# A change to a kernel

A Trainium2 kernel in raw Bass. Each change is traced through the code before it is run; then its result is given, and at the end why.

## The inputs

From the reference program:

~~~python
D_MODEL = 1024
BATCH = 1
SEQ = 512
DEPTH = 1
RMS_EPS = 1e-6
NEG_INF = -1e30
S5_WIDTH = D_MODEL // 2
S5_GROUP = 16
S5_GROUPS = S5_WIDTH // S5_GROUP
S5_STATE = 64
N_Q_HEADS = 16
N_KV_HEADS = 4
HEAD_DIM = 64
Q_PER_KV = N_Q_HEADS // N_KV_HEADS
WINDOW = 128
ATTN_BLOCK = 128
N_BUCKETS = 32
MAX_DISTANCE = 128
PEER_HEADS = 8
PEER_KEY_DIM = 128
N_SUB_KEYS = 128
N_EXPERTS = N_SUB_KEYS * N_SUB_KEYS
PEER_TOPK = 16
PEER_TOKEN_BLOCK = 128
Q_WIDTH = N_Q_HEADS * HEAD_DIM
KV_WIDTH = N_KV_HEADS * HEAD_DIM
GATE_WIDTH = 2 * D_MODEL
IN_WIDTH = S5_WIDTH + Q_WIDTH + 2 * KV_WIDTH + GATE_WIDTH
DEPTH_2 = 2
A_HEADS = 4
A_QK_DIM = 64
A_V_DIM = 2 * A_QK_DIM
B_Q_HEADS = 8
B_KV_HEADS = 2
B_HEAD_DIM = 64
BAND_BLOCK = 128
C_HEADS = 4
C_Q_RANK = 384
C_KV_RANK = 256
C_NOPE_DIM = 128
C_ROPE_DIM = 64
C_V_DIM = 128
ROPE_THETA = 10000.0
Q_BLOCK = 128
MIX_WIDTH = 512
N_BRANCH = 3
D_FF = 2816
EPS = 1e-6
NEG_INF_2 = -1e30
A_QK_COLS = A_HEADS * 2 * A_QK_DIM
def setup_inputs(seed=0):
    out = dict(first_inputs(seed))
    for name, value in second_inputs(seed + 1).items():
        if name != "x":
            out[name + "_2"] = value
    return out
def setup_inputs(seed=0):
    import zlib
    import numpy as np
    out = dict(_drawn_inputs(seed))
    spreads = {}
    factors = {'ln1_g': 7.16,
     'b_gate': 8.0,
     's5_lambda_re': 8.0,
     's5_log_step': 2.674,
     's5_b_re': 3.605,
     's5_b_im': 3.636,
     's5_c_re': 3.603,
     's5_c_im': 3.57,
     'q_norm_g': 8.0,
     'k_norm_g': 8.0,
     'rel_bias_table': 5.329,
     'attn_sinks': 8.0,
     'ln2_g': 8.0,
     'peer_w_query': 2.982,
     'peer_sub_keys': 2.987,
     'peer_u': 3.305,
     'peer_v': 2.954,
     'b_gate_2': 8.0,
     'b_sinks_2': 25.291,
     'c_q_norm_2': 8.0,
     'c_kv_norm_2': 8.0,
     'a_subln_2': 4.993,
     'ffn2_norm_2': 4.389}
    for name, (base, spread) in spreads.items():
        noise = np.random.default_rng([zlib.crc32(name.encode()), seed]).standard_normal(out[name].shape)
        drawn = base * np.exp(spread * noise) if base else spread * noise
        out[name] = __import__('jax').numpy.asarray(drawn.astype(out[name].dtype))
    for name, factor in factors.items():
        out[name] = (out[name] * factor).astype(out[name].dtype)
    return out
~~~

## The kernel

This version passes the check below. Parts that the changes do not touch are left out, as marked.

~~~python
from contextlib import ExitStack
import numpy as np
import concourse.bass as bass
from concourse import mybir
F32 = mybir.dt.float32
F32R = mybir.dt.float32r
U32 = mybir.dt.uint32
ALU = mybir.AluOpType
ACT = mybir.ActivationFunctionType
AX = mybir.AxisListType
P = 128
T = 512
D = 1024
KD = D // P
# ... lines 15 to 22 left out
STEPS = T // LAG
HEADS1, KV1 = 16, 4
PEER_H, TOPK, SUBK = 8, 16, 128
PICKS = PEER_H * TOPK
FF = 22
AH, BH = 4, 8
C_SCALE = 192.0 ** -0.5
RING = 4
RAWS = 2
WINDOW = 2 * TOPK
# ... lines 33 to 56 left out
        self.tile0, self.chunk0, self.chunks, self.share = tile0, chunk0, chunks, share
# ... lines 58 to 76 left out
AT_1, TILES_1, CHUNKS_1 = places(STAGES_1, 0)
PEER_OUT = CHUNKS_1
CHUNKS_1 += KD
AT_L, TILES_L, CHUNKS_L = places(STAGES_L, 0)
# ... lines 81 to 88 left out
        self.sem, self.before, self.per = sem, before, per
    def at(self, n, l, extra=0):
        if l is None:
            return n + extra
        if l is END:
            return self.before + DEPTH * self.per + n + extra
        return l * self.per + (self.before + n) + extra
# ... lines 96 to 99 left out
def build(nc, d):
    ctx = ExitStack()
    with ctx:
        base = (nc.sbuf_base + 511) // 512 * 512
        top = [base]
        def at(name, shape, dt, offset):
            return nc.alloc_sbuf_tensor_at(name, shape, dt, offset=offset)
# ... lines 107 to 112 left out
        xh = sb("xh", [P, KD, T], F32R)
        xl = sb("xl", [P, KD, T], F32R)
        raw = sb("raw", [P, RAWS, KD * P])
        wh = sb("wh", [P, RING, KD * P], F32R)
        wl = sb("wl", [P, RING, KD * P], F32R)
# ... lines 118 to 228 left out
        qp = a("qp", [P, PEER_H, T])
        kept = a("kept", [P, D])
        sc = a("sc", [P, 2, 4, SUBK])
# ... lines 232 to 243 left out
        token_rms = a("token_rms", [P, NB])
        token_scale = a("token_scale", [P, NB])
        expert = a("expert", [P, NB * PICKS], U32)
        pgate = a("pgate", [P, NB * PICKS])
# ... lines 248 to 265 left out
        psum = ctx.enter_context(nc.psum_tensor("bank", [P, 8 * T], F32))
        bank = [psum[:, i * T:(i + 1) * T] for i in range(8)]
        duo = [psum[:, 2 * i * T:2 * (i + 1) * T] for i in (0, 1)]
        summing = psum[:, 6 * T:8 * T]
        score, turn, total = bank[4:6], bank[6], bank[7]
        def sig(name, before, per):
            return Signal(ctx.enter_context(nc.semaphore(name)), before, per)
        def sem(name):
            return ctx.enter_context(nc.semaphore(name))
        w_loaded = [sem(f"w_loaded{i}") for i in range(RAWS)]
        w_hi = sig("w_hi", 0, 2 * FFN_HI + sum(AT_L[s].tiles for s in HI_STAGES))
        w_split = sig("w_split", TILES_1, TILES_L)
        product = sig("product", TILES_1, done_in_layer(TILES_L))
        acc_read = [sig(f"acc_read{b}", bank_before(b), bank_per_layer(b)) for b in range(4)]
# ... lines 280 to 284 left out
        total_read = sig("total_read", 2 + 8, 3 + 4 + 4 + 4)
# ... lines 286 to 297 left out
        score_read = sig("score_read", 32 + 20, 32 + 32)
# ... lines 299 to 302 left out
        turn_read = sig("turn_read", 1 + 2 + 32, 1 + 1 + 64)
# ... lines 304 to 329 left out
        s5_lags = sem("s5_lags")
        s5_lag_read = sem("s5_lag_read")
        s5_lagged = sem("s5_lagged")
        s5_in = sem("s5_in")
        s5_in_read = sem("s5_in_read")
        s5_state = sem("s5_state")
        s5_c_powers = sem("s5_c_powers")
        s5_out = sem("s5_out")
        s5_gelu = sem("s5_gelu")
# ... lines 339 to 344 stand in the diff
        p_gate = sem("p_gate")
        high_written = sig("high_written", 2, 2 * RING)
        x_half_read = sem("x_half_read")
        fetched = {r: sem(f"fetched_{r}") for r in FIRST_ROWS}
        keys_turned = sig("keys_turned", 0, 1)
        keys_folded = sig("keys_folded", 0, 1)
        p_dot = sem("p_dot")
        p_diag = sem("p_diag")
# ... lines 353 to 359 left out
        def chunk_bank(at_, j):
            c = at_.chunk0 + j
            return c % 4, c // 4
        def whole_at(at_, j, l, extra=0):
            if at_.share > 1:
                return product.sem, product.at(done(at_.tile0, l) + j + 1, l, extra)
            return product.sem, product.at(done(at_.tile0 + at_.first[j] + len(at_.chunks[j]), l), l, extra)
        def read_at(at_, j, l, extra=0):
            b, k = chunk_bank(at_, j)
            return acc_read[b].sem, acc_read[b].at(k + 1, l, extra)
# ... lines 370 to 373 left out
        SUB_KEY_PARTS = [(0, 0, 1), (0, 1, 1), (0, 2, 2), (0, 4, 4)] + [(tc, h0, 4) for tc in range(1, NB) for h0 in (0, 4)]
# ... lines 375 to 378 left out
        BATCH_A, BANKS_A = [[0], [1], [2], [3]], [score[0], score[1], turn, total]
        BATCH_C, BANKS_C = [[0, 1, 2], [3, 4]], [total, turn]
# ... lines 381 to 404 left out
            def next(self, key, k=1):
                self.n[key] = self.n.get(key, 0) + k
                return self.n[key]
# ... lines 408 to 415 left out
        def _(sp):
# ... lines 417 to 420 left out
            def load(n, l, source, nblk, extra=0):
                glob = n if l is None else TILES_1 + n
                slot = glob % RAWS
                if l is not None or n >= RAWS:
                    sp.wait_ge(w_split.sem, w_split.at(n + 1 - RAWS, l, extra))
                sp.dma_start(raw[:, slot, 0:nblk * P], source).then_inc(w_loaded[slot], 16)
# ... lines 427 to 448 left out
            sp.wait_ge(*read_at(AT_1["br_s"], 7, None))
# ... lines 450 to 499 left out
        def _(gp):
# ... lines 501 to 512 left out
            def split(n, l, nblk, extra=0, turns=0, behind_fetch=0):
                glob = n if l is None else TILES_1 + n
                slot, rslot = glob % RING, glob % RAWS
                w = nblk * P
                if l is not None or n >= RING:
                    gp.wait_ge(product.sem, product.at(done(n + 1 - RING, l), l, extra))
# ... lines 519 to 530 left out
                low_half(slot, rslot, w).then_inc(w_split.sem, 1)
# ... lines 532 to 534 left out
            def fetch(n):
# ... lines 536 to 539 left out
                if row_of[n] == "raw":
                    gp.wait_ge(w_split.sem, w_split.at(TILES_1, None))
# ... lines 542 to 545 left out
                elif row_of[n] in ("w1", "w3"):
                    gp.wait_ge(product.sem, product.at(TILES_1 - 2, None))
                elif row_of[n] == "w0":
                    gp.wait_ge(product.sem, product.at(TILES_1, None))
# ... lines 550 to 556 left out
                split(AT_1["query"].tile0 + j, None, KD)
# ... lines 558 to 560 left out
                split(AT_1["query"].tile0 + j, None, KD, behind_fetch=j - 5)
# ... lines 562 to 564 left out
            with gp.Fori(0, DEPTH) as l:
                def rest(tile, hi, nblk, extra=0):
                    slot, rslot = (TILES_1 + tile) % RING, (TILES_1 + tile) % RAWS
                    w = nblk * P
                    gp.wait_ge(w_hi.sem, w_hi.at(hi + 1, l, extra))
                    low_half(slot, rslot, w).then_inc(w_split.sem, 1)
# ... lines 571 to 592 left out
        def _(pe):
            def linear(at_, j, l, operand, ready=None, extra=(0, 0), share=(0, 1)):
                b, k_use = chunk_bank(at_, j)
                if share[0] == 0 and (l is not None or k_use > 0):
                    pe.wait_ge(acc_read[b].sem, acc_read[b].at(k_use, l, extra[1]))
                last = at_.chunks[j][-1][1] - 1
                for n, (k0, k1) in enumerate(at_.chunks[j]):
                    tile = at_.tile0 + at_.first[j] + n
                    slot = (tile if l is None else TILES_1 + tile) % RING
                    if share[0] == 0:
                        pe.wait_ge(w_split.sem, w_split.at(tile + 1, l, extra[0]))
                    step = (k1 - k0) // share[1] if share[1] > 1 else k1 - k0
                    for k in range(k0 + share[0] * step, k0 + (share[0] + 1) * step):
                        if ready and j == 0:
                            signal, first = ready
                            pe.wait_ge(signal.sem, signal.at(first + k + 1, l))
                        c = slice((at_.block(j) + k - k0) * P, (at_.block(j) + k - k0 + 1) * P)
                        ah, al = operand(k)
                        pe.matmul(bank[b][:], wh[:, slot, c], ah, start=k == 0, stop=False)
                        pe.matmul(bank[b][:], wh[:, slot, c], al, start=False, stop=False)
                        mm = pe.matmul(bank[b][:], wl[:, slot, c], ah, start=False, stop=k == last)
                    if share[0] == share[1] - 1:
                        mm.then_inc(product.sem, 1)
            def first_two(at_, l, ready):
                for j in range(2):
                    b, k_use = chunk_bank(at_, j)
                    if l is not None or k_use > 0:
                        pe.wait_ge(acc_read[b].sem, acc_read[b].at(k_use, l))
                pe.wait_ge(w_split.sem, w_split.at(at_.tile0 + 2, l))
                for k in range(KD):
                    pe.wait_ge(ready[0].sem, ready[0].at(ready[1] + k + 1, l))
                    c = slice(k * P, (k + 1) * P)
                    for j in range(2):
                        b, _k = chunk_bank(at_, j)
                        slot = (at_.tile0 + j if l is None else TILES_1 + at_.tile0 + j) % RING
# ... lines 628 to 630 left out
                        if k == KD - 1:
                            mm.then_inc(product.sem, 1)
            def normed(k):
# ... lines 634 to 639 left out
            def wait_total(l):
                n = use.next("total")
                if l is not None or n > 1:
                    pe.wait_ge(total_read.sem, total_read.at(n - 1, l))
            def wait_turn(l):
                n = use.next("turn")
                if l is not None or n > 1:
                    pe.wait_ge(turn_read.sem, turn_read.at(n - 1, l))
# ... lines 648 to 656 left out
            def sum_squares(l):
# ... lines 658 to 660 left out
                pe.matmul(total[:], ones[:], square_sum, start=True, stop=True).then_inc(summed.sem, 1)
# ... lines 662 to 680 left out
            def value_linear(at_, j0, l, operand):
# ... lines 682 to 686 left out
                for n in range(n_tiles):
                    tile = at_.tile0 + first + n
                    slot = (TILES_1 + tile) % RING
                    pe.wait_ge(w_split.sem, w_split.at(tile + 1, l))
                    for m in range(per_tile):
# ... lines 692 to 694 left out
                        for tb in range(NB):
                            b, k_use = chunk_bank(at_, j0 + tb)
                            if k == 0:
                                pe.wait_ge(acc_read[b].sem, acc_read[b].at(k_use, l))
# ... lines 699 to 702 left out
                    mm.then_inc(product.sem, 1)
# ... lines 704 to 708 left out
            def values(n, l, src, at_, j0):
                for f in range(n):
                    pe.wait_ge(*read_at(at_, j0 + f, l))
# ... lines 712 to 714 left out
            ready = normed_ready()
# ... lines 716 to 720 left out
            pe.matmul(turn[0:HEADS1, 0:3 * P], tabs[:, 0:HEADS1], tabs[:, HEADS1:], start=True, stop=True).then_inc(turned.sem, 1)
# ... lines 722 to 748 left out
            def steps_out(half):
# ... lines 750 to 756 left out
                for t in range(8 * half, 8 * half + 8):
                    cols = slice(t % 8 * STEPS, (t % 8 + 1) * STEPS)
# ... lines 759 to 767 left out
            for i, (stage, jj) in enumerate(BESIDE_S5):
                linear(AT_1[stage], jj, None, normed)
                if i in TURN_AFTER:
                    n = 2 * TURN_AFTER.index(i)
                    if n == 0:
                        pe.wait_ge(s5_powers, 1)
                        pe.wait_ge(turn_read.sem, turn_read.at(1, None))
                        pe.wait_ge(total_read.sem, total_read.at(1, None))
# ... lines 776 to 797 left out
            ready = operand_ready(4)
# ... lines 799 to 801 left out
            ready = operand_ready(4)
# ... lines 803 to 815 left out
            def values_pair_1(i):
# ... lines 817 to 819 left out
                pe.wait_ge(turn_read.sem, turn_read.at(3 + i + 2, None))
                for n in range(2):
                    qb = 2 * g + n
                    nk = min(qb + 1, 2)
                    for b in range(nk):
                        k = 2 * n + 2 - nk + b
                        for m in range(2):
                            r = 64 * m
                            mm = pe.matmul(total[r:r + 64, qb * P:(qb + 1) * P], v1[:, qb + 1 - nk + b, (2 * (h // 8) + m) * 64:(2 * (h // 8) + m) * 64 + 64],
# ... lines 829 to 831 left out
            for j in range(0, pairs + 6, 2):
                if j < pairs:
                    if j >= 2:
                        pe.wait_ge(score_read.sem, score_read.at(s0 + j, None))
                    h, g = item_1(j)
                    for n in range(2):
# ... lines 838 to 840 left out
                        for m in range(2):
                            r = 64 * m
                            mm = pe.matmul(score[m][:, (2 * n + 2 - nk) * P:(2 * n + 2) * P], q1[r:r + 64, h // 2, qb * P:(qb + 1) * P],
# ... lines 844 to 850 left out
                if j < pairs:
                    linear(AT_1["gate_a"], j // 4, None, normed, share=(j // 2 % 2, 2))
                if 4 <= j < pairs + 4:
                    turn_1(j - 3)
            t0 = use["total"] - 8
            for j in range(8):
                linear(AT_1["br_a"], j, None, lambda k: (q1h[:, k, :], attended_low(k)), (total_read, t0))
            ready = operand_ready(8)
            for j in range(8):
                linear(AT_1["out"], j, None, pair(mixh1, mixl1), ready)
            ready = normed_ready()
            def token_sums():
                wait_total(None)
                pe.wait_ge(sq_added.sem, KD - 1)
                for tc in range(NB):
                    mm = pe.matmul(total[:, tc:tc + 1], square_sum[:, tc * P:(tc + 1) * P], ones[:, 0:1], start=True, stop=True)
                mm.then_inc(summed.sem, 1)
            def sub_key_scores(n):
                tc, h0, heads = SUB_KEY_PARTS[n]
                for k in range(2):
                    t = pairs + 2 * n + k
                    pe.wait_ge(score_read.sem, score_read.at(t - 1, None))
                    for h in range(h0, h0 + heads):
                        c = (h % 4) * P
                        mm = pe.matmul(score[k][:, c:c + P], qp[64 * k:64 * k + 64, h, tc * P:(tc + 1) * P],
                                       sk[64 * k:64 * k + 64, h, :], start=h == h0, stop=h == h0 + heads - 1, skip_group_check=True)
                    mm.then_inc(scored.sem, 1)
# ... lines 878 to 880 left out
                    mm = pe.transpose(duo[tc % 2][:, k * P:(k + 1) * P], xn[:, k, tc * P:(tc + 1) * P], ident[:])
                mm.then_inc(x_turned, 1)
            def turn_back(tc):
                pe.wait_ge(p_kept, tc + 1)
                for k in range(KD):
                    if tc == NB - 1 and k == KD // 2:
                        mm.then_inc(p_turn, 1)
                        pe.wait_ge(p_kept, NB + 1)
# ... lines 889 to 900 stand in the diff
            linear(query, 2, None, normed, share=(1, 2))
            linear(query, 3, None, normed)
            linear(query, 4, None, normed, share=(0, 2))
            pe.wait_ge(*read_at(query, 2, None))
            pe.wait_ge(*read_at(query, 3, None))
            sub_key_scores(2)
            linear(query, 4, None, normed, share=(1, 2))
            linear(query, 5, None, normed)
            pe.wait_ge(w_split.sem, w_split.at(query.tile0 + 8, None))
            for k in range(KD):
                if k == KD // 2:
                    pe.wait_ge(*read_at(query, 4, None))
                    pe.wait_ge(*read_at(query, 5, None))
                    token_vectors(0)
                c = slice(k * P, (k + 1) * P)
                for j in (6, 7):
                    b, k_use = chunk_bank(query, j)
                    slot = (query.tile0 + j) % RING
                    if k == 0:
                        pe.wait_ge(acc_read[b].sem, acc_read[b].at(k_use, None))
                    pe.matmul(bank[b][:], wh[:, slot, c], xh[:, k, :], start=k == 0, stop=False)
                    pe.matmul(bank[b][:], wh[:, slot, c], xl[:, k, :], start=False, stop=False)
                    mm = pe.matmul(bank[b][:], wl[:, slot, c], xh[:, k, :], start=False, stop=k == KD - 1)
                    if k == KD // 2 - 1 and j == 7:
                        mm.then_inc(x_half_read, 1)
                    if k == KD - 1:
                        mm.then_inc(product.sem, 1)
            pe.wait_ge(*read_at(query, 6, None))
            pe.wait_ge(*read_at(query, 7, None))
            sub_key_scores(3)
            token_vectors(1)
            for q in range(WINDOWS):
# ... lines 933 to 935 left out
                if q % 2 == 1 and q + 3 < WINDOWS:
                    sub_key_scores((q + 3) // 2 + 2)
# ... lines 938 to 950 left out
            with pe.Fori(0, DEPTH) as l:
                use = Counter(**ONE_AHEAD)
                def ffn(up, down):
                    ready = normed_ready()
                    at_ = AT_L[up]
                    first_two(at_, l, ready)
                    sum_squares(l)
                    for j in range(2, 4):
                        linear(at_, j, l, normed)
                    with pe.Fori(0, 10) as i:
                        for j in range(4):
                            linear(at_, j, l, normed, None, (i * 4 + 4, i + 1))
                    at_ = AT_L[down]
                    ready = operand_ready(FF)
                    for j in range(8):
                        linear(at_, j, l, pair(hh, hl), ready)
                ffn("up1", "down1")
                ready = normed_ready()
                first_two(AT_L["in_a"], l, ready)
# ... lines 970 to 975 left out
                for s in range(18):
                    if s < 16:
                        h, qb = divmod(s, NB)
                        for m in range(2):
                            if s > 0:
                                pe.wait_ge(score_read.sem, score_read.at(2 * s + m - 1, l))
# ... lines 982 to 989 left out
                    if s > 1 and s % 4 == 1:
                        h = (s - 2) // 4
                        wait_total(l)
                        pe.wait_ge(turn_read.sem, turn_read.at(t_base + 4 * h + 4, l))
# ... lines 994 to 999 left out
                pe.wait_ge(score_read.sem, score_read.at(32, l))
                pe.wait_ge(turn_read.sem, turn_read.at(use["turn"], l))
                pe.wait_ge(total_read.sem, total_read.at(use["total"], l))
# ... lines 1003 to 1019 left out
                def values_pair_b(i):
# ... lines 1021 to 1024 left out
                    pe.wait_ge(turn_read.sem, turn_read.at(t_base + i + 2, l))
# ... lines 1026 to 1032 left out
                for s in range(0, items_b + 6, 2):
                    if s < items_b:
                        if s > 1:
                            pe.wait_ge(score_read.sem, score_read.at(32 + s, l))
# ... lines 1037 to 1060 left out
                pe.wait_ge(total_read.sem, total_read.at(use["total"], l))
# ... lines 1062 to 1066 left out
                for j in range(8):
                    linear(AT_L["uq"], j, l, pair(chh, chl), (xn_ready, a0))
                    if j == 0:
                        pe.wait_ge(turn_read.sem, turn_read.at(use["turn"], l))
# ... lines 1071 to 1080 left out
                for s in range(18):
# ... lines 1082 to 1093 left out
                    if s >= 8 and s % 8 < 2:
                        h = 2 * (s // 8 - 1) + s % 8
                        wait_total(l)
                        pe.wait_ge(turn_read.sem, turn_read.at(t_base + s - 1, l))
# ... lines 1098 to 1106 left out
                ready = operand_ready(8)
# ... lines 1108 to 1113 left out
        def _(act):
# ... lines 1115 to 1119 left out
            def norm(n, l, source, ready, width, hi, beside):
# ... lines 1121 to 1132 left out
                act.wait_ge(summed.sem, summed.at(use.next("total"), l))
                inverse_root(rstd[:], total[:], width).then_inc(total_read.sem, 1)
                for k in range(n):
                    full, dst = hi(k)
                    act.wait_ge(full_ready.sem, full_ready.at(use.next("xn"), l))
                    act.activation(dst, full, ACT.Copy).then_inc(hi_ready.sem, 1)
            def high_and_square(k, l, gain, ready, warmed=True):
                act.wait_ge(*ready)
                act.activation(xh[:, k, :], x[:, k, :], ACT.Copy, scale=gain).then_inc(hi_ready.sem, 1)
# ... lines 1142 to 1150 left out
            def root(l):
                act.wait_ge(summed.sem, summed.at(use.next("total"), l))
                inverse_root(rstd[:], total[:], D).then_inc(total_read.sem, 1)
            def token_root(l):
                act.wait_ge(turned.sem, turned.at(use.next("turn"), l))
                inverse_root(v_scale, turn[:, 0:NB], D).then_inc(turn_read.sem, 1)
                act.drain()
            def read_values(at_, j0, l, scaled):
                act.wait_ge(*whole_at(at_, j0 + NB - 1, l))
                for tb in range(NB):
                    b, _k = chunk_bank(at_, j0 + tb)
                    act.activation(vt[:, tb, :], bank[b][:], ACT.Copy, scale=v_scale[:, tb:tb + 1] if scaled else 1.0).then_inc(acc_read[b].sem, 1)
            def batch(norms, banks, l, source, ready, width, hi):
# ... lines 1164 to 1172 left out
                for tiles_ in norms:
                    root = batch_work[tiles_[0]]
                    act.activation(root, root, ACT.Exp, scale=-0.5).then_inc(group_root.sem, 1)
                use.next("group", len(norms))
                for k in sum(norms, []):
                    use.next("xn")
                    act.wait_ge(full_ready.sem, full_ready.at(use.next("full"), l))
                    act.activation(hi(k), source(k), ACT.Copy).then_inc(hi_ready.sem, 1)
# ... lines 1181 to 1184 left out
            def copy_turn(dst, l, src=None):
                act.wait_ge(turned.sem, turned.at(use.next("turn"), l))
                act.activation(dst, turn[:] if src is None else src, ACT.Copy).then_inc(turn_read.sem, 1)
            def gate(at_, j, l, dst, bias):
                act.wait_ge(*whole_at(at_, j, l))
                b, _k = chunk_bank(at_, j)
                act.activation(dst, bank[b][:], ACT.Tanh, bias=bias, scale=0.5).then_inc(acc_read[b].sem, 1)
            def scan_step():
                act.wait_ge(c1_loaded, 16)
                act.activation(s5v("step"), c1[:, 32:48], ACT.Exp).then_inc(s5_act, 1)
            def scan_decay():
                act.wait_ge(s5_sin, 1)
                act.activation(s5v("mag"), s5v("lrs"), ACT.Exp).then_inc(s5_act, 1)
# ... lines 1198 to 1210 left out
            for j in range(S5_CH):
                act.wait_ge(*whole_at(AT_1["u"], j, None))
                b, _k = chunk_bank(AT_1["u"], j)
                act.activation(u1[:, j, :].rearrange("p (a n) -> p a n", a=LAG), bank[b][:].rearrange("p (n a) -> p a n", a=LAG),
                               ACT.Copy).then_inc(acc_read[b].sem, 1)
                act.wait_ge(*read_at(AT_1["u"], j, None))
# ... lines 1217 to 1219 left out
            act.activation(c_neg, c_im[:], ACT.Copy, scale=-1.0).then_inc(s5_neg, 1)
            def read_beside(i):
# ... lines 1222 to 1226 left out
                b, _k = chunk_bank(AT_1[stage], jj)
                act.wait_ge(*whole_at(AT_1[stage], jj, None))
                act.activation(dst, bank[b][:], ACT.Copy).then_inc(acc_read[b].sem, 1)
            def copy_powers(n):
                ri, q = divmod(n, 4)
                act.wait_ge(s5_turned, n + 1)
                act.activation(to_state[:, ri, 4 * q:4 * q + 4, :].rearrange("p t s -> p (t s)"), (turn, total)[n % 2][:],
                               ACT.Copy).then_inc(s5_copied, 1)
# ... lines 1235 to 1244 left out
            def gelu_steps(half):
                act.wait_ge(s5_out, half + 1)
                part = y_step[:, 16 * half:16 * half + 16, :].rearrange("p (t h) n -> p h t n", h=2)
                for h in range(2):
                    act.activation(part[:, h, :, :], (turn, total)[h][:].rearrange("p (t n) -> p t n", n=STEPS), ACT.Gelu).then_inc(s5_gelu, 1)
# ... lines 1250 to 1280 left out
            for f in range(2):
                copy_turn(v1[:, :, f * P:(f + 1) * P], None, turn[:].rearrange("p (b e) -> p b e", b=NB))
            def head_squares(j):
                act.wait_ge(*read_at(AT_1["q" if j < 8 else "k"], j if j < 8 else j - 8, None))
# ... lines 1285 to 1287 left out
            def query_root():
                act.wait_ge(qk_sum, 8)
                act.activation(q_rms[:], score[0][:, 0:HEADS1 * NB], ACT.Sqrt, bias=eps[:], scale=1.0 / 64).then_inc(qk_root, 1)
            def key_root(j):
                act.wait_ge(qk_sum, j + 1)
                act.activation(qk_work[2 + j % 2], score[(j + 1) % 2][:], ACT.Sqrt, bias=eps[:], scale=1.0 / 64).then_inc(qk_root, 1)
            for j in range(2):
                head_squares(j)
            for j in range(4):
                act.wait_ge(*whole_at(AT_1["glu"], 2 * j + 1, None))
                b, _k = chunk_bank(AT_1["glu"], 2 * j + 1)
                if j >= 2:
                    act.wait_ge(op_ready.sem, op_ready.at(4 + j - 1, None))
                act.activation(work[:, j % 2, :], bank[b][:], ACT.Tanh, scale=0.5).then_inc(acc_read[b].sem, 1)
# ... lines 1302 to 1309 left out
            act.wait_ge(*whole_at(AT_1["br_s"], 7, None))
            pairs = HEADS1 * NB // 2
            for j in range(pairs + 5):
                if 4 <= j < pairs + 4:
                    i = j - 4
                    lo = (1 - item_1(i)[1]) * P
                    copy_turn(pt1[:, i % 2, lo:T], None, turn[:, lo:T])
                if j < pairs and j % 2 == 0:
                    act.wait_ge(max_ready.sem, max_ready.at(j // 2 + 1, None))
                    for i in (j, j + 1):
                        h, g = item_1(i)
                        c = 2 * (i % 4)
                        for n in range(2):
                            p_ = p_tile_1(i)[:, (2 * n + (g == 0 and n == 0)) * P:(2 * n + 2) * P]
                            act.activation(p_, p_, ACT.Exp, bias=stat[:, c + n:c + n + 1], accum_out=stat[:, 8 + c + n:9 + c + n])
                        act.activation(stat[:, 16 + c:18 + c], stat[:, c:c + 2], ACT.Exp,
                                       bias=c1[:, 48 + h:49 + h]).then_inc(exp_ready.sem, 1)
                if j >= 5 and j % 4 == 1:
                    m = (j - 5) // 4
                    if m == 0:
                        act.wait_ge(*read_at(AT_1["br_s"], 7, None))
                    gate(AT_1["gate_a"], m, None, gate1[:, m, :], cs[:, 8 + m:9 + m])
            skip_total(8)
            for k in range(KD):
# ... lines 1334 to 1349 stand in the diff
                if tc < NB - 1:
                    act.wait_ge(p_mixed, (tc + 1) * PICKS)
                    act.activation(kept[:], summing, ACT.Copy).then_inc(p_kept, 1)
                    return
                act.wait_ge(p_mixed_half, 1)
                act.activation(kept[:, 0:T], summing[:, 0:T], ACT.Copy).then_inc(p_kept, 1)
                act.wait_ge(p_mixed, NB * PICKS)
                act.activation(kept[:, T:2 * T], summing[:, T:2 * T], ACT.Copy).then_inc(p_kept, 1)
            gate_exp(0)
            act.activation(warm, warm, ACT.Gelu)
            for q in range(WINDOWS):
# ... lines 1361 to 1366 left out
                for g, size in enumerate(sizes):
# ... lines 1368 to 1371 left out
                    for n in range(n0, n0 + size):
                        act.activation(weight[:, n:n + 1], active[:, n:n + 1], ACT.Copy, scale=pgate[:, n:n + 1])
                    act.drain()
                    for n in range(n0, n0 + size):
                        if n >= DIAGS:
                            act.wait_ge(p_mixed, n - DIAGS + 1)
                        act.activation(diag[:, n % DIAGS, :], ident[:], ACT.Copy, scale=weight[:, n:n + 1]).then_inc(p_diag, 1)
# ... lines 1379 to 1385 left out
            for k in range(KD):
                c = PEER_OUT + k
                high_and_square(k, None, next_gain[:, k:k + 1], (acc_read[c % 4].sem, c // 4 + 1))
# ... lines 1389 to 1391 left out
            with act.Fori(0, DEPTH) as l:
# ... lines 1393 to 1395 left out
                def gate_l(br, j, bias):
                    act.wait_ge(*read_at(AT_L[f"gate_{br}"], j, l))
                    act.activation(gates[:, j, :], gates[:, j, :], ACT.Tanh, bias=bias, scale=0.5).then_inc(gate_ready.sem, 1)
                def rounded(tile, l, extra=0, landed=0):
                    glob = TILES_1 + tile
                    slot, rslot = glob % RING, glob % RAWS
                    act.wait_ge(product.sem, product.at(done(tile + 1 - RING, l), l, extra))
                    act.wait_ge(w_loaded[rslot], l * (16 * TILES_L // RAWS) + (16 * (glob // RAWS + 1)) + landed)
                    act.activation(wh[:, slot, :], raw[:, rslot, :], ACT.Copy).then_inc(w_hi.sem, 1)
                def rounded_stage(name):
                    for n in range(AT_L[name].tiles):
                        rounded(AT_L[name].tile0 + n, l)
                def ffn(up, down, following):
# ... lines 1409 to 1411 left out
                    with act.Fori(0, 11) as i:
                        for p in range(2):
                            ba, ka = chunk_bank(at_, 2 * p)
                            act.wait_ge(acc_read[ba].sem, acc_read[ba].at(ka + 1, l, i))
                            act.activation(work[:, p, :], work[:, p, :], ACT.Silu).then_inc(silu_ready.sem, 1)
                            for n in range(2):
                                rounded(at_.tile0 + RING + 2 * p + n, l, i * 4, i * (16 * 4 // RAWS))
                    at_ = AT_L[down]
                    for n in range(RING, at_.tiles):
                        rounded(at_.tile0 + n, l)
# ... lines 1422 to 1431 left out
                act.activation(cs[:, 40:42], cs[:, 40:42], ACT.Exp).then_inc(lam_exp.sem, 1)
# ... lines 1433 to 1446 left out
                batch(BATCH_A, BANKS_A, l, lambda k: oraw[:, k, :], lambda k: (total_read.sem, total_read.at(use["total"] - 3 + k, l)),
# ... lines 1448 to 1471 left out
                def squares_c(k):
                    act.wait_ge(*read_at(AT_L["in_c"], k, l))
                    act.activation(batch_work[k], craw[:, k, :], ACT.Square).then_inc(sq_ready.sem, 1)
                def root_c(g, width):
# ... lines 1476 to 1479 left out
                    act.activation(root, root, ACT.Exp, scale=-0.5).then_inc(group_root.sem, 1)
                def high_c(g):
                    for k in BATCH_C[g]:
                        use.next("xn")
                        act.wait_ge(full_ready.sem, full_ready.at(use.next("full"), l))
                        act.activation(chh[:, k, :], craw[:, k, :], ACT.Copy).then_inc(hi_ready.sem, 1)
# ... lines 1486 to 1496 left out
                for s in range(18):
                    if s < 16:
                        act.wait_ge(max_ready.sem, max_ready.at(32 + s + 1, l))
                        act.activation(work[:, s % 4, :], score[s % 2][:], ACT.Exp, bias=stat[:, s % 4:s % 4 + 1],
                                                    scale=C_SCALE, accum_out=stat[:, 8 + s % 4:9 + s % 4]).then_inc(exp_ready.sem, 1)
# ... lines 1502 to 1508 left out
                for j in range(KD):
                    act.wait_ge(mix_summed.sem, mix_summed.at(j + 1, l))
                    b, _k = chunk_bank(AT_L["br_c"], j)
                    act.activation(mixh[:, j, :], bank[b][:], ACT.Copy, scale=0.5).then_inc(mix_high.sem, 1)
# ... lines 1513 to 1527 left out
        def _(dve):
# ... lines 1529 to 1538 left out
            def norm(n, l, src, gain, emit):
                first = use["xn"]
                use.next("xn", n)
                for k in range(n + 1):
                    if k < n:
                        if k == 0:
                            dve.wait_ge(total_read.sem, total_read.at(use.next("total"), l))
# ... lines 1546 to 1569 left out
            def low_and_add(k, l, gain):
                dve.wait_ge(hi_ready.sem, hi_ready.at(use.next("xn"), l))
                dve.scalar_tensor_tensor(xl[:, k, :], x[:, k, :], gain, f32(xh[:, k, :]), ALU.mult, ALU.subtract).then_inc(xn_ready.sem, 1)
# ... lines 1573 to 1579 left out
            def readout(at_, j, l, op, extra=(0, 0), times=1):
                dve.wait_ge(*whole_at(at_, j, l, extra[0]))
                b, _k = chunk_bank(at_, j)
                op(bank[b][:]).then_inc(acc_read[b].sem, 1)
# ... lines 1584 to 1595 left out
            def normalise(t, l, slot, w, sink):
# ... lines 1597 to 1605 left out
                dve.tensor_scalar(work[:, slot, 0:w], work[:, slot, 0:w], r_, None, ALU.mult).then_inc(prob_ready.sem, 1)
# ... lines 1607 to 1693 left out
            dve.wait_ge(turned.sem, turned.at(use.next("turn"), None))
            dve.tensor_tensor(brow, turn[0:HEADS1, 0:3 * P], nmask[:], ALU.add).then_inc(turn_read.sem, 1)
# ... lines 1696 to 1747 left out
            for half in range(2):
# ... lines 1749 to 1754 left out
                dve.tensor_tensor(work[:, 1, :], c_, score[1][:], ALU.mult).then_inc(s5_in_read, 1)
# ... lines 1756 to 1804 left out
            for j in range(4):
                dve.wait_ge(*read_at(AT_1["glu"], 2 * j + 1, None))
                t_ = work[:, 2 + j % 2, :]
                if j == 0:
                    dve.wait_ge(turn_read.sem, turn_read.at(3, None))
# ... lines 1810 to 1815 left out
            dve.reciprocal(q_scale[:], q_rms[:])
# ... lines 1817 to 1819 left out
            for j in range(8):
                dve.wait_ge(*read_at(AT_1["gate_s"], j, None))
                readout(AT_1["br_s"], j, None,
# ... lines 1823 to 1827 left out
            use.next("turn", 2)
# ... lines 1829 to 1831 left out
            for t in range(pairs // 2 + 3):
                if t < pairs // 2:
                    c = 4 * (t % 2)
                    for i in (2 * t, 2 * t + 1):
                        h, g = item_1(i)
                        tile, bank_ = p_tile_1(i), score[i % 2]
# ... lines 1838 to 1843 left out
                        ins.then_inc(score_read.sem, 1)
# ... lines 1845 to 1857 left out
                if t >= 4 and t % 2 == 0:
                    dve.wait_ge(summed.sem, summed.at(use.next("total"), None))
                    split(total[:], q1h[:, (t - 4) // 2, :], attended_low((t - 4) // 2)).then_inc(total_read.sem, 1)
                if 1 <= t < pairs // 2 + 1:
# ... lines 1862 to 1866 left out
                    dve.reciprocal(r_, r_)
# ... lines 1868 to 1874 left out
            for j in range(8):
                dve.wait_ge(*read_at(AT_1["gate_a"], j, None))
                readout(AT_1["br_a"], j, None,
                        lambda ps, j=j: dve.scalar_tensor_tensor(work[:, 2 + j % 2, :], gate1[:, j, :], 1.0, ps, ALU.add, ALU.mult))
                settle()
                dve.tensor_tensor(mix1[:, j, :], mix1[:, j, :], work[:, 2 + j % 2, :], ALU.add)
                settle()
                split(mix1[:, j, :], mixh1[:, j, :], mixl1[:, j, :], 0.5).then_inc(op_ready.sem, 1)
            dve.wait_ge(x_back, 16)
            use.next("sq", KD)
# ... lines 1885 to 1893 stand in the diff
                for b, (src, key) in enumerate(jobs):
                    dve.max(value(key, 0), src)
                settle()
                for b, (src, key) in enumerate(jobs):
                    dve.max_index(index(key, 0), value(key, 0), src)
                    dve.match_replace(left[b], value(key, 0), src, LOW)
                settle()
                for b, (src, key) in enumerate(jobs):
                    dve.max(value(key, 8), left[b])
                settle()
                for b, (src, key) in enumerate(jobs):
                    dve.max_index(index(key, 8), value(key, 8), left[b])
                settle()
            both = (0, 1)
            def read_scores(n):
                tc, h0, n_heads = SUB_KEY_PARTS[n]
# ... lines 1910 to 1917 stand in the diff
                    read_scores(heads[0])
                elif q % 2 == 0:
                    read_scores(q // 2 + 2)
                top16([(sc[:, k, 2 * (q % 2) + h, :], (h, k)) for h in heads for k in range(2)], SUBK,
                      lambda key, o: vals[:, key[0], key[1], o:o + 8], lambda key, o: idx[:, key[0], key[1], o:o + 8])
            def pick_pairs(q, heads=both):
                hs = slice(heads[0], heads[-1] + 1)
                grid = [P, len(heads), TOPK, TOPK]
                dve.tensor_copy(idxf[:, hs].rearrange("p h k j -> p (h k j)"), idx[:, hs].rearrange("p h k j -> p (h k j)"))
# ... lines 1927 to 1931 left out
            def pick_experts(q, heads=both):
                hs = slice(heads[0], heads[-1] + 1)
# ... lines 1934 to 1948 left out
                cols = slice(q * WINDOW + heads[0] * TOPK, q * WINDOW + (heads[-1] + 1) * TOPK)
                e0, e1 = (eid[:, k, hs, :].rearrange("p h k -> p (h k)") for k in range(2))
                dve.scalar_tensor_tensor(expert[:, cols], e0, float(SUBK), e1, ALU.mult, ALU.add).then_inc(p_pick, 1)
                dve.tensor_tensor(pgate[:, cols].rearrange("p (h k) -> p h k", h=len(heads)), best[:, hs],
                                  best[:, hs, 0:1].to_broadcast([P, len(heads), TOPK]), ALU.subtract).then_inc(p_best, 1)
                settle()
            def gates_of(q):
                dve.wait_ge(p_exp, q + 1)
                g_ = pgate[:, q * WINDOW:(q + 1) * WINDOW].rearrange("p (h k) -> p h k", h=2)
                dve.tensor_reduce(gsum[:], g_, AX.X, ALU.add)
                settle()
                dve.reciprocal(gsum[:], gsum[:])
                settle()
                dve.tensor_tensor(g_, g_, gsum[:].unsqueeze(2).to_broadcast([P, 2, TOPK]), ALU.mult).then_inc(p_gate, 1)
                settle()
            def add_block(tc):
                dve.wait_ge(p_turn, tc + 1)
                for h in range(2):
                    part = x[:, 4 * h:4 * h + 4, tc * P:(tc + 1) * P]
                    ins = dve.tensor_tensor(part, part, duo[tc % 2][:, h * T:(h + 1) * T].rearrange("p (k t) -> p k t", k=4), ALU.add)
                ins.then_inc(p_added, 1)
# ... lines 1970 to 1975 stand in the diff
            gates_of(0)
            dve.tensor_copy(next_gain[:], lc_all[:, 0:KD])
            for q in range(WINDOWS):
                tc = q // 4
                if q % 4 == 0:
                    dve.wait_ge(x_turned, tc + 1)
                for g in range(WINDOW // QUAD):
                    for n in range(q * WINDOW + g * QUAD, q * WINDOW + (g + 1) * QUAD):
                        row = row_tiles[row_of[n]][:, 0:D]
                        dve.wait_ge(fetched[row_of[n]], 16 * row_use[n])
                        dve.scalar_tensor_tensor(row, row, token_scale[:, tc:tc + 1], duo[tc % 2], ALU.mult, ALU.mult,
# ... lines 1987 to 2010 left out
            for half in range(2):
                dve.wait_ge(p_turn, NB + half)
                for k in range(4 * half, 4 * half + 4):
                    c = PEER_OUT + k
                    part = x[:, k, (NB - 1) * P:NB * P]
                    dve.tensor_tensor(part, part, duo[(NB - 1) % 2][:, k * P:(k + 1) * P], ALU.add).then_inc(acc_read[c % 4].sem, 1)
# ... lines 2017 to 2021 left out
            with dve.Fori(0, DEPTH) as l:
                use = Counter()
                def rstd_ready():
                    dve.wait_ge(total_read.sem, total_read.at(use.next("total"), l))
                def scaled(dst, scale=None):
                    if scale is None:
                        return lambda ps: dve.tensor_tensor(dst, ps, rstd[:], ALU.mult)
                    return lambda ps: dve.scalar_tensor_tensor(dst, ps, scale, rstd[:], ALU.mult, ALU.mult)
                def lcol(name, n=0):
                    return lc[:, LC[name] + n:LC[name] + n + 1]
                def ffn(up, down, gain):
# ... lines 2033 to 2037 left out
                    with dve.Fori(0, 11) as i:
                        for p in range(2):
# ... lines 2040 to 2046 left out
                            cols = bass.ds(i * (2 * T) + p * T, T)
                            split(h_, hhf[:, cols], hlf[:, cols]).then_inc(op_ready.sem, 1)
# ... lines 2049 to 2053 left out
                def branch(br, first):
                    for j in range(8):
# ... lines 2056 to 2060 left out
                        elif br == "b":
                            dve.wait_ge(*whole_at(AT_L["br_b"], j, l))
                            b, _k = chunk_bank(AT_L["br_b"], j)
                            dve.scalar_tensor_tensor(bank[b][:], g_, 1.0, bank[b][:], ALU.add, ALU.mult)
                            settle()
                            dve.tensor_tensor(mix[:, j, :], mix[:, j, :], bank[b][:], ALU.add).then_inc(acc_read[b].sem, 1)
                        else:
                            dve.wait_ge(*whole_at(AT_L["br_c"], j, l))
                            b, _k = chunk_bank(AT_L["br_c"], j)
                            ins = dve.scalar_tensor_tensor(bank[b][:], g_, 1.0, bank[b][:], ALU.add, ALU.mult)
                            if j > 1:
                                ins.then_inc(acc_read[(b - 2) % 4].sem, 1)
                            settle()
                            dve.tensor_tensor(bank[b][:], mix[:, j, :], bank[b][:], ALU.add).then_inc(mix_summed.sem, 1)
                            if j > 0:
                                mix_rest(j - 1)
                    if br == "c":
                        mix_rest(KD - 1)
                        settle()
                        for j in (KD - 2, KD - 1):
                            b, _k = chunk_bank(AT_L["br_c"], j)
                            dve.memset(stat[:, 55 + j:56 + j], 0.0).then_inc(acc_read[b].sem, 1)
                    settle()
                def mix_rest(j):
                    b, _k = chunk_bank(AT_L["br_c"], j)
                    dve.wait_ge(mix_high.sem, mix_high.at(j + 1, l))
                    dve.scalar_tensor_tensor(mix_low(j), bank[b][:], 0.5, f32(mixh[:, j, :]), ALU.mult, ALU.subtract).then_inc(op_ready.sem, 1)
                def head_out(c):
                    dve.wait_ge(summed.sem, summed.at(use.next("total"), l))
                    split(total[:], oh[:, c, :], ol[:, c, :]).then_inc(total_read.sem, 1)
# ... lines 2091 to 2129 left out
                for s in range(18):
                    if s < 16:
# ... lines 2132 to 2134 left out
                        for m in range(2):
                            dve.wait_ge(scored.sem, scored.at(2 * s + m + 1, l))
                            dve.scalar_tensor_tensor(work[:, w0 + m, :], bias, -(2.0 ** (-2 * (h + 1))), score[m][:],
                                                     ALU.mult, ALU.add).then_inc(score_read.sem, 1)
# ... lines 2139 to 2154 left out
                    if s > 1 and s % 4 == 1:
                        dve.wait_ge(summed.sem, summed.at(use.next("total"), l))
                        dve.tensor_copy(oraw[:, (s - 2) // 4, :], total[:]).then_inc(total_read.sem, 1)
# ... lines 2158 to 2174 left out
                for t in range(items_b // 2 + 3):
                    if t < items_b // 2:
                        for i in (2 * t, 2 * t + 1):
# ... lines 2178 to 2182 left out
                            dve.scalar_tensor_tensor(p_tile_b(i)[:, 0:w], rel_b[:, c0:c0 + w], -(2.0 ** -(head_b(h) + 1)), score[i % 2][:, 0:w],
                                                     ALU.mult, ALU.add).then_inc(score_read.sem, 1)
# ... lines 2185 to 2267 left out
def tiles(w, cols=None):
# ... lines 2269 to 2378 left out
~~~

## The check

Each version is built for the chip and then run in the instruction-level simulator with its race detector on. The run must end, and the outputs must be finite and agree with the reference within bounds. A version can fail by a data race, a semaphore race, a deadlock, NaN or inf, wrong values, a read of memory that it has not written, or a refusal by the build. The simulator fills memory that was never written with NaN and refuses most reads of bytes that still belong to an earlier tile. The race detector takes semaphore waits and drains, with what follows from them, as order. Queue order serves between TensorE's matmuls and transposes, except in the row-tile case below; on another engine it does not order a compute instruction's write after an earlier compute instruction's read, whatever the distance. It also counts as data races, when nothing orders them, two engines on one PSUM bank and 32-partition quadrant, reads included; two matmuls from different row tiles of one tiling mode into one bank and quadrant; and two Pool instructions in which different Q7 cores both read or both write the same 16 partitions, the cores being counted from each operand's start partition. A wait on an engine's compute instruction covers its earlier compute instructions. Most reads of SBUF or PSUM bytes last written under another tensor's name are refused, padding included.

## Change 1, to the kernel above

~~~diff
--- before.py
+++ after.py
@@ -339,6 +339,8 @@
         s5_y_out = sem("s5_y_out")
         s5_y_in = [sem(f"s5_y_in{j}") for j in range(S5_CH)]
         brow_ready = sem("brow_ready")
+        query_first = sem("query_first")
+        query_first_read = sem("query_first_read")
         p_pick = sem("p_pick")
         p_best = sem("p_best")
         p_exp = sem("p_exp")
@@ -889,12 +891,27 @@
                     mm = pe.transpose(duo[tc % 2][:, k * P:(k + 1) * P], kept[:, k * P:(k + 1) * P], ident[:])
                 mm.then_inc(p_turn, 1)
             query = AT_1["query"]
-            linear(query, 0, None, normed, ready)
-            token_sums()
-            linear(query, 1, None, normed, share=(0, 2))
-            pe.wait_ge(*read_at(query, 0, None))
-            sub_key_scores(0)
-            linear(query, 1, None, normed, share=(1, 2))
+            def first_query(k, out, tokens):
+                slot, c = query.tile0 % RING, slice(k * P, (k + 1) * P)
+                pe.matmul(out[:, tokens], wh[:, slot, c], xh[:, k, tokens], start=k == 0, stop=False)
+                pe.matmul(out[:, tokens], wh[:, slot, c], xl[:, k, tokens], start=False, stop=False)
+                return pe.matmul(out[:, tokens], wl[:, slot, c], xh[:, k, tokens], start=False, stop=k == KD - 1)
+            pe.wait_ge(turn_read.sem, turn_read.at(use["turn"], None))
+            pe.wait_ge(w_split.sem, w_split.at(query.tile0 + 1, None))
+            for k in range(KD):
+                pe.wait_ge(ready[0].sem, ready[0].at(ready[1] + k + 1, None))
+                mm = first_query(k, turn, slice(0, P))
+            mm.then_inc(query_first, 1)
+            b, k_use = chunk_bank(query, 0)
+            pe.wait_ge(acc_read[b].sem, acc_read[b].at(k_use, None))
+            for k in range(KD):
+                if k == 3:
+                    pe.wait_ge(query_first_read, 1)
+                    sub_key_scores(0)
+                    token_sums()
+                mm = first_query(k, bank[b], slice(P, T))
+            mm.then_inc(product.sem, 1)
+            linear(query, 1, None, normed)
             linear(query, 2, None, normed, share=(0, 2))
             pe.wait_ge(*read_at(query, 1, None))
             sub_key_scores(1)
@@ -1334,16 +1351,19 @@
                 gain2 = c1[:, C1["ln2"] + k:C1["ln2"] + k + 1]
                 high_and_square(k, None, gain2, read_at(AT_1["out"], k, None), False)
                 act.activation(xn[:, k, :], x[:, k, :], ACT.Copy, scale=gain2).then_inc(scaled_x, 1)
+            act.wait_ge(query_first, 1)
+            act.activation(qp[:, 0, 0:P], turn[:, 0:P], ACT.Copy).then_inc(query_first_read, 1)
             act.wait_ge(summed.sem, summed.at(use.next("total"), None))
             act.activation(token_rms[:], total[:, 0:NB], ACT.Sqrt, bias=eps[:], scale=1.0 / D).then_inc(total_read.sem, 1)
             for j in range(8):
                 b, _k = chunk_bank(AT_1["query"], j)
                 act.wait_ge(*whole_at(AT_1["query"], j, None))
-                act.activation(qp[:, j, :], bank[b][:], ACT.Copy).then_inc(acc_read[b].sem, 1)
+                tokens = slice(P if j == 0 else 0, T)
+                act.activation(qp[:, j, tokens], bank[b][:, tokens], ACT.Copy).then_inc(acc_read[b].sem, 1)
             def gate_exp(q):
                 act.wait_ge(p_best, q + 2)
                 cols = slice(q * WINDOW, (q + 1) * WINDOW)
-                act.activation(pgate[:, cols], pgate[:, cols], ACT.Exp).then_inc(p_exp, 1)
+                act.activation(pgate[:, cols], pgate[:, cols], ACT.Exp, scale=token_scale[:, q // 4:q // 4 + 1]).then_inc(p_exp, 1)
             def keep(tc):
                 if tc > 0:
                     act.wait_ge(p_turn, tc)
@@ -1885,9 +1905,6 @@
             for j in range(8):
                 readout(AT_1["out"], j, None, lambda ps, j=j: dve.tensor_tensor(x[:, j, :], x[:, j, :], ps, ALU.add))
                 low_and_add(j, None, c1[:, C1["ln2"] + j:C1["ln2"] + j + 1])
-            dve.wait_ge(total_read.sem, total_read.at(use.next("total"), None))
-            dve.reciprocal(token_scale[:], token_rms[:])
-            settle()
             LOW = -3.0e38
             def top16(jobs, n, value, index):
                 left = [sc2[:, b * n:(b + 1) * n] for b in range(len(jobs))]
@@ -1910,8 +1927,8 @@
                 h0 %= 4
                 for k in range(2):
                     dve.wait_ge(scored.sem, scored.at(s0 + pairs + 2 * n + k + 1, None))
-                    dve.tensor_scalar(sc[:, k, h0:h0 + n_heads, :].rearrange("p h n -> p (h n)"), score[k][:, h0 * P:(h0 + n_heads) * P],
-                                      token_scale[:, tc:tc + 1], None, ALU.mult).then_inc(score_read.sem, 1)
+                    dve.tensor_copy(sc[:, k, h0:h0 + n_heads, :].rearrange("p h n -> p (h n)"),
+                                    score[k][:, h0 * P:(h0 + n_heads) * P]).then_inc(score_read.sem, 1)
                 settle()
             def pick_keys(q, heads=both):
                 if q == 0:
@@ -1970,6 +1987,9 @@
             for h in both:
                 pick_keys(0, (h,))
                 pick_pairs(0, (h,))
+                if h == 0:
+                    dve.wait_ge(total_read.sem, total_read.at(use.next("total"), None))
+                    dve.reciprocal(token_scale[:], token_rms[:])
                 pick_experts(0, (h,))
             read_scores(2)
             pick_keys(1)
~~~

### Trace

**1. The hunks, in order.**
- Semaphores: `query_first` and `query_first_read` are added.
- PE: query chunk 0 is split. Tokens 0:P go into `turn` (bank 6), tokens P:T into `bank[b]`. `sub_key_scores(0)` and `token_sums()` move between k=2 and k=3 of the second part. Chunk 1 is no longer shared.
- ACT: a copy `turn[:, 0:P]` to `qp[:, 0, 0:P]` is added; chunk 0's copy covers P:T only. `gate_exp` gains `scale=token_scale[:, q // 4...]`.
- DVE: the `total_read` wait, the reciprocal and a `settle()` leave their place before `top16`. `read_scores` becomes a plain `tensor_copy`.
- DVE: the wait and reciprocal reappear between `pick_pairs(0, (0,))` and `pick_experts(0, (0,))`.

**2. Is `turn` free when PE writes it?** PE waits `turn_read.at(use["turn"], None)`. The signal's `before` is `1 + 2 + 32` = 35: the `brow` turn, two `v1` turns, and 32 probability turns. The 32 agrees with ACT's `copy_turn` for `4 <= j < pairs + 4`, with pairs = 16*4//2 = 32. `values_pair_1` waits at `3 + i + 2`, so the same base of 3 holds. All 35 reads have completed before the first matmul. The S5 uses of `turn` lie further back on PE. The new use does not call `use.next("turn")` and ACT's read does not increment `turn_read`, so the 35 is undisturbed for the layer loop.

**3. Who writes bank 6 next, and can it meet ACT's read?** `summing` is banks 6 and 7, used by the PEER windows. PE waits `query_first_read` at k == 3, long before those windows. `token_sums` writes bank 7, after that same wait. While ACT reads bank 6, PE writes only `bank[b]` for k = 0, 1, 2, with b in 0..3. No shared bank results.

**4. Accumulation bits.** In `turn` the group starts at k = 0 over columns 0:P and stops at k = 7, with no other group open there. In `bank[b]`, `start=k == 0` clears the bank's bits and 24 matmuls add into P:T. The interruption at k = 3 uses banks 4, 5 and 7. The Trainium skill's PSUM page makes a `first_mm` clear local to its own bank, so the open sum survives. Columns 0:P of that bank are stale, and ACT reads `bank[b][:, tokens]` with `tokens = slice(P, T)` for j = 0. Not read.

**5. Operands of `first_query`.** `slot = query.tile0 % RING` is the l=None slot of `linear`. Columns `k * P` match the printed code for chunks 6 and 7, which uses the same form on `query.tile0 + j`. `w_split.at(query.tile0 + 1, None)` equals `linear`'s wait for tile j=0. `ready[0].at(ready[1] + k + 1, None)` is the wait used in `first_two`. It is taken in the first loop for all k, so the second loop needs no wait. Three products per k are kept: wh·xh, wh·xl, wl·xh. The slices are 128 and 384 columns, within one bank.

**6. Counts on `product` and `acc_read`.** `product` rises once, on the last matmul of the second part, so the weight slot is not released while either part reads it. The wait `acc_read[b].at(k_use, None)` is kept. ACT increments `acc_read[b]` once for j = 0. Nothing shifts for chunks 1 to 7 or for Pool's splits.

**7. Are the `qp` reads ordered?** `SUB_KEY_PARTS[0]` is (0, 0, 1): head 0, tokens 0:128, exactly the new copy, behind `query_first_read` ≥ 1. Part 1 is head 1, after `read_at(query, 1, None)`; chunk 1 is whole by then. Part 2 reads heads 2 and 3, after their waits. Part 4, (1, 0, 4), reads head 0's tokens 128:256. ACT wrote them at j = 0, before the j = 1 copy already waited for. Ordered, and no column of `qp` is left unwritten.

**8. Can the engines wait in a ring?** ACT finishes the `high_and_square` loop, which with DVE's `low_and_add` supplies all eight `ready` steps. PE then raises `query_first`; ACT copies and raises `query_first_read`; PE runs part 0 and the token sums. Part 0 waits `score_read` at 31 and 32, attention reads already done by DVE. ACT waits `summed` second, which PE raises after part 0. DVE needs `scored` for part 0 first and `total_read` afterwards, in the order PE produces `scored` and `summed`. Part 1 needs `score_read` 33 and 34, raised by `read_scores(0)`, before DVE's new `total_read` wait. ACT's chunk 0 copy follows `token_rms`, whose inputs need nothing from chunk 0. No ring closes.

**9. Is `token_scale` ready for its readers?** On DVE `use.next("total")` is still called once, with the same value. ACT's `gate_exp(0)` waits `p_best` ≥ 2. Window 0 raises it once per head, both times after the reciprocal; a wait on a DVE instruction covers earlier ones. Later windows wait higher: q = 15 waits 17, and the total is 2 + 15 = 17. DVE's own later reads of `token_scale` follow the `settle()` that ends `pick_experts`. The dropped `settle()` after the reciprocal is thus replaced.

**10. Does removing the early wait expose `sc`?** The first DVE write of `sc` follows `scored`, which depends on `query_first`, which depends on the last `xn_ready` from DVE. So DVE work up to the last low half is covered. What lay only behind `summed` is the read of `square_sum` and, for ACT's `qp` write, the last square addition. Part 0's `qp` write may now precede both, its `sc` write only the read. Would they overwrite the squares? The offsets of the square buffers and of `sc` are left out, so no overlap is shown. The other buffers (`sc2`, `vals`) are written after the `settle()` in `read_scores`. This remains the main uncertainty.

**11. Are the values the same?** Before, each score was multiplied by its token's `token_scale`, a positive number. Without it, order within a token's 128 keys and among the pair sums is unchanged but for rounding. `pgate` holds `best - best[0]`, now unscaled; `Exp` with scale `token_scale[:, tc]` restores the factor, as ACTIVATE computes func(scale * in + bias). Four windows of 32 picks make one 128-token block, so `q // 4` is the right column. `expert` uses indices only. Removing the rounding multiply can flip only near-ties. The middle of `pick_pairs` and `pick_experts` is left out; the printed consumers of scores are consistent.

**12. Legality.** `tensor_copy` takes one PSUM input and writes SBUF, same width as before. A [P, 1] SBUF scale on ACT is the documented pointer form, and the diag copies use it too. Each new semaphore has one increment and one waiting value, so no two increments can meet a wait. No SBUF is added.

**13. Weighing.** The riskiest new access is PE's write of `turn` beside ACT's reads; it is closed by `turn_read.at(use["turn"], None)` in front and `query_first_read` behind. The deferred scale is closed by `p_best` ≥ 2. The only open point is a possible overlap of `sc` or `qp` with the squares, which the printed lines do not show. The forecast is a pass.

Verdict before the run: it passes the check (chance of passing: 82 in 100).

### Result

The version passed the check.

## Why change 1 passed

A near version failed with a data race:

~~~text
PsumBankConflict: PSUM bank conflict (core 0): Activation READ(bank) and the earlier PE WRITE(bank) both use PSUM bank 0, partitions 0-31, and nothing orders them: the earlier instruction is PE instruction #1940 and engine Activation is only synchronized with PE instructions through #1931.
Prior Instruction I-7962 :  PE Matmult out=[dt.float32@bank_set+128:[[4096, 128], [1, 384]]] in=[dt.float32r@xh_50_set+1152:[[4096, 128], [1, 384]], dt.float32r@wl_54_set+2304:[[4096, 128], [1, 128]]] start_tensor_calc=False stop_tensor_calc=False tile_size=(128, 128) tile_position=(0, 0) 
[cut]
~~~

From that version to this one:

~~~diff
--- before.py
+++ after.py
@@ -892,17 +892,17 @@
                 mm.then_inc(p_turn, 1)
             query = AT_1["query"]
-            def first_query(k, tokens):
-                b, _k = chunk_bank(query, 0)
+            def first_query(k, out, tokens):
                 slot, c = query.tile0 % RING, slice(k * P, (k + 1) * P)
-                pe.matmul(bank[b][:, tokens], wh[:, slot, c], xh[:, k, tokens], start=k == 0, stop=False)
-                pe.matmul(bank[b][:, tokens], wh[:, slot, c], xl[:, k, tokens], start=False, stop=False)
-                return pe.matmul(bank[b][:, tokens], wl[:, slot, c], xh[:, k, tokens], start=False, stop=k == KD - 1)
-            b, k_use = chunk_bank(query, 0)
-            pe.wait_ge(acc_read[b].sem, acc_read[b].at(k_use, None))
+                pe.matmul(out[:, tokens], wh[:, slot, c], xh[:, k, tokens], start=k == 0, stop=False)
+                pe.matmul(out[:, tokens], wh[:, slot, c], xl[:, k, tokens], start=False, stop=False)
+                return pe.matmul(out[:, tokens], wl[:, slot, c], xh[:, k, tokens], start=False, stop=k == KD - 1)
+            pe.wait_ge(turn_read.sem, turn_read.at(use["turn"], None))
             pe.wait_ge(w_split.sem, w_split.at(query.tile0 + 1, None))
             for k in range(KD):
                 pe.wait_ge(ready[0].sem, ready[0].at(ready[1] + k + 1, None))
-                mm = first_query(k, slice(0, P))
+                mm = first_query(k, turn, slice(0, P))
             mm.then_inc(query_first, 1)
+            b, k_use = chunk_bank(query, 0)
+            pe.wait_ge(acc_read[b].sem, acc_read[b].at(k_use, None))
             for k in range(KD):
                 if k == 3:
@@ -910,5 +910,5 @@
                     sub_key_scores(0)
                     token_sums()
-                mm = first_query(k, slice(P, T))
+                mm = first_query(k, bank[b], slice(P, T))
             mm.then_inc(product.sem, 1)
             linear(query, 1, None, normed)
@@ -1353,5 +1353,5 @@
                 act.activation(xn[:, k, :], x[:, k, :], ACT.Copy, scale=gain2).then_inc(scaled_x, 1)
             act.wait_ge(query_first, 1)
-            act.activation(qp[:, 0, 0:P], bank[chunk_bank(AT_1["query"], 0)[0]][:, 0:P], ACT.Copy).then_inc(query_first_read, 1)
+            act.activation(qp[:, 0, 0:P], turn[:, 0:P], ACT.Copy).then_inc(query_first_read, 1)
             act.wait_ge(summed.sem, summed.at(use.next("total"), None))
             act.activation(token_rms[:], total[:, 0:NB], ACT.Sqrt, bias=eps[:], scale=1.0 / D).then_inc(total_read.sem, 1)
~~~

The weak place is chunk 0 of `query`, now computed in two parts. ACT copies tokens 0:P out of PSUM while PE already runs `mm = first_query(k, bank[b], slice(P, T))` for k = 0, 1, 2. Only at k == 3 does PE wait `query_first_read`. What keeps this right is the destination of the first part, `mm = first_query(k, turn, slice(0, P))`: ACT reads bank 6 while PE writes the query bank. In front, `turn_read.at(use["turn"], None)` covers earlier reads of `turn`; behind, `query_first_read` precedes any later PE write there.

The near version put both parts in `bank[b]`. Its message names an ACT read and PE #1940 on bank 0, partitions 0-31. The matmul has 384 columns; `xh` offset 1152 = 2*512 + 128, so k = 2, and it uses `wl`, the last of that k. ACT is synchronized through #1931, which is likely the one carrying `query_first`; 1940 - 1931 = 9, three matmuls for each of three k. Disjoint columns did not help. The rule is in the check's text, bank and quadrant, reads included; the Trainium skill's PSUM page agrees and reports real collisions for TensorE writes against ScalarE reads. The near version on a chip: not run.

The trace in hindsight. The forecast was right. Step 3 decided it: ACT reads bank 6 while PE writes only the query bank, with step 2's 1 + 2 + 32 = 35 closing the earlier reads. Step 4's "24 matmuls add into P:T" is false: 24 write there, the first (`start=k == 0`) overwrites and 23 accumulate; the conclusion stands. Steps 7, 8 and 9 recount correctly (31 and 32, 33 and 34, 17).

Step 10 rested on left-out offsets; its `settle()` remark on `sc2` and `vals` does not order them after PE's read of `square_sum`. The pass settles that overlap doubt for the simulator only. Step 11 rested partly on left-out middles of `pick_pairs` and `pick_experts`; the pass shows the values within bounds.

To carry over. When one chunk's product is split so that another engine can read the first part early, check that the later matmuls go to a different PSUM bank until the read is waited for, since disjoint columns of one bank and quadrant still conflict.
